# A change to a kernel

A Trainium2 kernel in Tile. Each change is traced through the code before it is run; then its result is given, and at the end why.

## The reference

~~~python
import math
import jax, jax.numpy as jnp
from jax import lax
import numpy as np
D_MODEL = 1024
BATCH = 1
SEQ = 4096
DEPTH = 1
D_HYENA = 768
D_LRU = 768
D_MIX = D_HYENA + D_LRU
N_HYENA_GROUPS = 12
N_LRU_HEADS = 12
LRU_HEAD_DIM = D_LRU // N_LRU_HEADS
D_IN = 4 * D_HYENA + 2 * D_LRU
HYENA_SHORT_CONV = 3
LRU_CONV = 4
FILTER_EMB_DIM = 33
FILTER_BANDS = (FILTER_EMB_DIM - 1) // 2
FILTER_HIDDEN = 64
FILTER_TARGET = 1e-2
FAST_DECAY_PCT = 0.3
SLOW_DECAY_PCT = 1.5
MIN_DECAY = math.log(FILTER_TARGET) / FAST_DECAY_PCT
MAX_DECAY = math.log(FILTER_TARGET) / SLOW_DECAY_PCT
LRU_C = 8.0
EPS = 1e-6
kernel_name = "hymba_hyena_rglru_bidir_block"
def _rmsnorm(x, g):
    xf = x.astype(jnp.float32)
    y = xf * lax.rsqrt(jnp.mean(xf * xf, axis=-1, keepdims=True) + EPS)
    return (y * g.astype(jnp.float32)).astype(x.dtype)
def _dwconv(u, w, b, pad_lo, pad_hi):
    L = u.shape[1]
    up = jnp.pad(u, ((0, 0), (pad_lo, pad_hi), (0, 0)))
    y = b
    for k in range(w.shape[0]):
        y = y + up[:, k:k + L, :] * w[k]
    return y
def _hyena_filter(L, w1, b1, f1, w2, b2, f2, w3, b3, f3, w4):
    f32 = jnp.float32
    t = jnp.linspace(0.0, 1.0, L, dtype=f32)[:, None]
    w = (2.0 * math.pi / L) * jnp.arange(L, dtype=f32)[:, None]
    f = jnp.linspace(1e-4, FILTER_BANDS - 1, FILTER_BANDS, dtype=f32)[None, :]
    z = jnp.concatenate([t, jnp.cos(w * f), -jnp.sin(w * f)], axis=-1)
    h = jnp.sin(f1.astype(f32) * (z @ w1.astype(f32) + b1.astype(f32)))
    h = jnp.sin(f2.astype(f32) * (h @ w2.astype(f32) + b2.astype(f32)))
    h = jnp.sin(f3.astype(f32) * (h @ w3.astype(f32) + b3.astype(f32)))
    h = h @ w4.astype(f32)
    deltas = jnp.linspace(MIN_DECAY, MAX_DECAY, D_HYENA, dtype=f32)
    window = jnp.exp(-t * jnp.abs(deltas)[None, :])
    h_fwd = h[:, :D_HYENA] * window
    h_bwd = h[:, D_HYENA:] * window
    k = jnp.concatenate([h_fwd, jnp.zeros((1, D_HYENA), f32), h_bwd[:0:-1]], axis=0)
    return k / (jnp.sum(jnp.abs(k), axis=0, keepdims=True) + EPS)
def _fft_conv(u, k):
    L = u.shape[1]
    U = jnp.fft.rfft(u, n=2 * L, axis=1)
    K = jnp.fft.rfft(k, n=2 * L, axis=0)
    return jnp.fft.irfft(U * K[None], n=2 * L, axis=1)[:, :L]
def _lin_comb(c1, c2):
    a1, b1 = c1
    a2, b2 = c2
    return a1 * a2, a2 * b1 + b2
def _rglru_dir(xb, wa, ba, wx, bx, lam):
    B, L, _ = xb.shape
    xh = xb.reshape(B, L, N_LRU_HEADS, LRU_HEAD_DIM)
    r = jax.nn.sigmoid(jnp.einsum('blhi,hij->blhj', xh, wa).reshape(B, L, D_LRU) + ba)
    i = jax.nn.sigmoid(jnp.einsum('blhi,hij->blhj', xh, wx).reshape(B, L, D_LRU) + bx)
    log_a = -LRU_C * r * jax.nn.softplus(-lam)
    a = jnp.exp(log_a)
    mult = jnp.sqrt(-jnp.expm1(2.0 * log_a))
    mult = mult.at[:, 0].set(1.0)
    _, h = lax.associative_scan(_lin_comb, (a, mult * (i * xb)), axis=1)
    return h
def setup_inputs(seed: int = 0) -> dict:
    key = jax.random.key(seed)
    ks = iter(jax.random.split(key, 40))
    f32 = jnp.float32
    def nrm(shape, scale):
        return jax.random.normal(next(ks), shape, f32) * scale
    x = jax.random.normal(next(ks), (BATCH, SEQ, D_MODEL), f32)
    a_c = jax.random.uniform(next(ks), (DEPTH, 2, D_LRU), f32, 0.9, 0.999)
    a_base = a_c ** (1.0 / LRU_C)
    lru_lam = jnp.log(a_base) - jnp.log1p(-a_base)
    return {
        "x": x,
        "norm_g": 1.0 + nrm((DEPTH, D_MODEL), 0.02),
        "w_in": nrm((DEPTH, D_MODEL, D_IN), D_MODEL ** -0.5),
        "hy_conv_w": nrm((DEPTH, HYENA_SHORT_CONV, 3 * D_HYENA), HYENA_SHORT_CONV ** -0.5),
        "hy_conv_b": nrm((DEPTH, 3 * D_HYENA), 0.02),
        "flt_w1": nrm((DEPTH, FILTER_EMB_DIM, FILTER_HIDDEN), FILTER_EMB_DIM ** -0.5),
        "flt_b1": nrm((DEPTH, FILTER_HIDDEN), 0.02),
        "flt_f1": 1.0 + nrm((DEPTH, FILTER_HIDDEN), 0.02),
        "flt_w2": nrm((DEPTH, FILTER_HIDDEN, FILTER_HIDDEN), FILTER_HIDDEN ** -0.5),
        "flt_b2": nrm((DEPTH, FILTER_HIDDEN), 0.02),
        "flt_f2": 1.0 + nrm((DEPTH, FILTER_HIDDEN), 0.02),
        "flt_w3": nrm((DEPTH, FILTER_HIDDEN, FILTER_HIDDEN), FILTER_HIDDEN ** -0.5),
        "flt_b3": nrm((DEPTH, FILTER_HIDDEN), 0.02),
        "flt_f3": 1.0 + nrm((DEPTH, FILTER_HIDDEN), 0.02),
        "flt_w4": nrm((DEPTH, FILTER_HIDDEN, 2 * D_HYENA), FILTER_HIDDEN ** -0.5),
        "hy_skip": nrm((DEPTH, D_HYENA), 0.5),
        "lru_conv_w": nrm((DEPTH, LRU_CONV, D_LRU), LRU_CONV ** -0.5),
        "lru_conv_b": nrm((DEPTH, D_LRU), 0.02),
        "lru_wa": nrm((DEPTH, 2, N_LRU_HEADS, LRU_HEAD_DIM, LRU_HEAD_DIM), LRU_HEAD_DIM ** -0.5),
        "lru_ba": nrm((DEPTH, 2, D_LRU), 0.02),
        "lru_wx": nrm((DEPTH, 2, N_LRU_HEADS, LRU_HEAD_DIM, LRU_HEAD_DIM), LRU_HEAD_DIM ** -0.5),
        "lru_bx": nrm((DEPTH, 2, D_LRU), 0.02),
        "lru_lam": lru_lam,
        "hy_out_g": 1.0 + nrm((DEPTH, D_HYENA), 0.02),
        "lru_out_g": 1.0 + nrm((DEPTH, D_LRU), 0.02),
        "w_out": nrm((DEPTH, D_MIX, D_MODEL), D_MIX ** -0.5),
        "final_g": 1.0 + nrm((D_MODEL,), 0.02),
    }
def reference(x, norm_g, w_in, hy_conv_w, hy_conv_b, flt_w1, flt_b1, flt_f1,
              flt_w2, flt_b2, flt_f2, flt_w3, flt_b3, flt_f3, flt_w4, hy_skip,
              lru_conv_w, lru_conv_b, lru_wa, lru_ba, lru_wx, lru_bx, lru_lam,
              hy_out_g, lru_out_g, w_out, final_g):
    f32 = jnp.float32
    L = x.shape[1]
    for l in range(DEPTH):
        xn = _rmsnorm(x, norm_g[l])
        proj = jnp.einsum('bld,de->ble', xn, w_in[l]).astype(f32)
        o = 0
        hy_in = proj[..., o:o + 3 * D_HYENA]; o += 3 * D_HYENA
        hy_gate = proj[..., o:o + D_HYENA]; o += D_HYENA
        lru_in = proj[..., o:o + D_LRU]; o += D_LRU
        lru_gate = proj[..., o:o + D_LRU]
        hy = _dwconv(hy_in, hy_conv_w[l].astype(f32), hy_conv_b[l].astype(f32), 1, 1)
        v = hy[..., :D_HYENA]
        x0 = hy[..., D_HYENA:2 * D_HYENA]
        x1 = hy[..., 2 * D_HYENA:]
        kfilt = _hyena_filter(L, flt_w1[l], flt_b1[l], flt_f1[l], flt_w2[l], flt_b2[l],
                              flt_f2[l], flt_w3[l], flt_b3[l], flt_f3[l], flt_w4[l])
        u = v * x1
        y_hy = x0 * (_fft_conv(u, kfilt) + hy_skip[l].astype(f32) * u)
        xb = _dwconv(lru_in, lru_conv_w[l].astype(f32), lru_conv_b[l].astype(f32), 1, 2)
        h_f = _rglru_dir(xb, lru_wa[l, 0].astype(f32), lru_ba[l, 0].astype(f32),
                         lru_wx[l, 0].astype(f32), lru_bx[l, 0].astype(f32),
                         lru_lam[l, 0].astype(f32))
        h_b = _rglru_dir(xb[:, ::-1], lru_wa[l, 1].astype(f32), lru_ba[l, 1].astype(f32),
                         lru_wx[l, 1].astype(f32), lru_bx[l, 1].astype(f32),
                         lru_lam[l, 1].astype(f32))[:, ::-1]
        y_lru = h_f + h_b
        y_cat = jnp.concatenate([
            _rmsnorm(y_hy, hy_out_g[l]) * jax.nn.silu(hy_gate),
            _rmsnorm(y_lru, lru_out_g[l]) * jax.nn.silu(lru_gate)], axis=-1)
        y = jnp.einsum('ble,ed->bld', y_cat.astype(x.dtype), w_out[l])
        x = x + y.astype(x.dtype)
    return _rmsnorm(x, final_g)
_drawn_inputs = setup_inputs
def setup_inputs(seed=0):
    import zlib
    import numpy as np
    out = dict(_drawn_inputs(seed))
    spreads = {}
    factors = {'norm_g': 3.19,
     'hy_conv_b': 4.44,
     'flt_b1': 8.0,
     'flt_f1': 8.0,
     'flt_b2': 8.0,
     'flt_f2': 8.0,
     'flt_b3': 8.0,
     'flt_f3': 64.0,
     'lru_ba': 25.488,
     'lru_bx': 23.331,
     'hy_out_g': 35.928,
     'lru_out_g': 33.237,
     'final_g': 7.85}
    for name, (base, spread) in spreads.items():
        noise = np.random.default_rng([zlib.crc32(name.encode()), seed]).standard_normal(out[name].shape)
        drawn = base * np.exp(spread * noise) if base else spread * noise
        out[name] = __import__('jax').numpy.asarray(drawn.astype(out[name].dtype))
    for name, factor in factors.items():
        out[name] = (out[name] * factor).astype(out[name].dtype)
    return out
~~~

## The kernel

This version passes the check below.

~~~python
import itertools
import math
from contextlib import ExitStack
import numpy as np
import concourse.bass as bass
import concourse.tile as tile
from concourse import mybir
from concourse.masks import make_identity
from concourse._compat import with_exitstack
F32 = mybir.dt.float32
F32R = mybir.dt.float32r
AF = mybir.ActivationFunctionType
ALU = mybir.AluOpType
PSUM = bass.MemoryType.PSUM
DRAM = bass.MemoryType.DRAM
P = 128
L = 4096
D = 1024
C = 768
CB = C // P
KT = D // P
TC = 512
NCH = L // TC
NX = 12
S3 = 0.85
AHEAD = 3
EPS = 1e-6
TWO_PI = 2.0 * math.pi
CW1 = 6.28125
CW2 = float(np.float32(np.floor((TWO_PI - CW1) * 2.0 ** 22) / 2.0 ** 22))
CW3 = float(np.float32(TWO_PI - CW1 - CW2))
MAGIC = 1.5 * 2.0 ** 23
PI_LO = 3.1415925
def shape_constants():
    f = np.float32
    t = np.linspace(0.0, 1.0, L, dtype=f)
    w = f(2.0 * math.pi / L) * np.arange(L, dtype=f)
    bands = np.linspace(1e-4, 15, 16, dtype=f)
    ang = (w[:, None] * bands[None, :]).astype(f).astype(np.float64)
    z = np.concatenate([t[:, None], np.cos(ang), -np.sin(ang)], 1).astype(f)
    zf = np.zeros((P, L), f)
    zf[:33] = z.T
    zf[64:97, 1:] = z[:0:-1].T
    tn = np.zeros((P, 64), f)
    tn[:64] = -t.reshape(64, 64)
    trev = np.ones(L, f)
    trev[1:] = t[:0:-1]
    tn[64:] = -trev.reshape(64, 64)
    lo, hi = math.log(1e-2) / 0.3, math.log(1e-2) / 1.5
    absd = np.abs(np.linspace(lo, hi, C, dtype=f))[None, :]
    pp = np.arange(128)[:, None].astype(np.float64)
    k1 = np.arange(64)[None, :].astype(np.float64)
    fa = np.zeros((128, 128))
    fa[:, :64] = np.cos(TWO_PI * pp * k1 / 128)
    fa[:, 64:] = -np.sin(TWO_PI * pp * k1 / 128)
    fa[:, 64] = np.cos(math.pi * pp[:, 0])
    j = np.arange(64)
    tb = np.zeros((128, 65, 128))
    ib = np.zeros((128, 65, 128))
    for k in range(65):
        th = TWO_PI * ((j[:, None] * (k + 128 * j[None, :])) % 8192) / 8192
        c, s = np.cos(th), np.sin(th)
        if k == 0 or k == 64:
            r = 0 if k == 0 else 64
            tb[r:r + 64, k, :64] = c
            tb[r:r + 64, k, 64:] = -s
        else:
            tb[:64, k, :64] = c
            tb[:64, k, 64:] = -s
            tb[64:, k, :64] = s
            tb[64:, k, 64:] = c
        wre = np.concatenate([c.T, s.T], 1)
        wim = np.concatenate([-s.T, c.T], 1)
        if k == 0:
            wre[:, 64:] = 0
            wim[:, 64:] = 0
        if k == 64:
            wre = np.concatenate([np.zeros((64, 64)), c.T], 1)
            wim = np.concatenate([np.zeros((64, 64)), -s.T], 1)
        ib[:64, k], ib[64:, k] = wre, wim
    p64 = np.arange(64)[None, :].astype(np.float64)
    kk = np.arange(64)[:, None].astype(np.float64)
    fi = np.zeros((128, 64))
    fi[:64] = 2 * np.cos(TWO_PI * kk * p64 / 128) / 8192
    fi[0] = 1.0 / 8192
    fi[64:] = -2 * np.sin(TWO_PI * kk * p64 / 128) / 8192
    fi[64] = np.cos(math.pi * p64[0]) / 8192
    return dict(c_zf=zf, c_tn=tn, c_absd=absd.astype(f), c_fa=fa.astype(f), c_tb=tb.astype(f),
                c_ib=ib.astype(f), c_fi=fi.astype(f))
@with_exitstack
def tile_hymba_block(ctx: ExitStack, tc: tile.TileContext, a: dict, out: bass.AP, dbg=None):
    nc = tc.nc
    dram = ctx.enter_context(tc.tile_pool(name="dram", bufs=1, space=DRAM))
    cst = ctx.enter_context(tc.tile_pool(name="cst", bufs=1))
    xs = [[dram.tile([P, 2, TC], F32, name=f"xs{n}_{kt}") for kt in range(KT)] for n in range(NCH)]
    xb_d = [dram.tile([P, L], F32, name=f"xbd{b}") for b in range(CB)]
    ut_d = dram.tile([L, C], F32, name="utd")
    x0_d = [dram.tile([P, L], F32, name=f"x0d{b}") for b in range(CB)]
    y_d = [[dram.tile([P, L], F32, name=f"yd{r}_{b}") for b in range(CB)] for r in range(2)]
    yf_d = [dram.tile([P, L], F32, name=f"yfd{b}") for b in range(CB)]
    s_d = [dram.tile([2, CB, P, TC], F32, name=f"sd{n}") for n in range(NCH)]
    ef_d = dram.tile([2, 64, 64, C], F32, name="efd")
    eu_d = dram.tile([2, 64, 64, C], F32, name="eud")
    ey_d = dram.tile([2, 64, 64, C], F32, name="eyd")
    ident = cst.tile([P, P], F32, name="ident")
    make_identity(nc, ident)
    ones = cst.tile([P, 1], F32, name="ones")
    nc.vector.memset(ones, 1.0)
    epsb = cst.tile([P, 1], F32, name="epsb")
    nc.vector.memset(epsb, EPS)
    rn = cst.tile([P, CB], F32, name="rn")
    main = ctx.enter_context(tc.tile_pool(name="main", bufs=1))
    psctx = ExitStack()
    pcfg = dict(pool=psctx.enter_context(tc.tile_pool(name="psa", bufs=1, space=PSUM)), mm=2, aux=2)
    right = ExitStack()
    xpool = right.enter_context(tc.tile_pool(name="xpool", bufs=1, side="right"))
    NW = 10
    def mm_ps():
        return pcfg["pool"].tile([P, TC], F32, name="mm", bufs=pcfg["mm"])
    def aux_ps():
        return pcfg["pool"].tile([P, 2, 512], F32, name="aux", bufs=pcfg["aux"])
    blocks = lambda ap: ap.rearrange("(b c) -> b c", c=P)
    rows2 = lambda ap: ap.rearrange("d (b c) -> (d b) c", c=P)
    groups = [
        [("ng", blocks(a["norm_g"][0]), 8), ("lcw", rows2(a["lru_conv_w"][0]), 24), ("lcb", blocks(a["lru_conv_b"][0]), 6),
         ("hcw", rows2(a["hy_conv_w"][0]), 54), ("hcb", blocks(a["hy_conv_b"][0]), 18)],
        [("ba", rows2(a["lru_ba"][0]), 12), ("bx", rows2(a["lru_bx"][0]), 12), ("lam", rows2(a["lru_lam"][0]), 12),
         ("hog", blocks(a["hy_out_g"][0]), 6), ("log", blocks(a["lru_out_g"][0]), 6)]
        + [(n, a["flt_" + n], 1) for n in ("b1", "f1", "b2", "f2", "b3", "f3")],
    ]
    par = {}
    def load_params(gi, eng):
        rows = cst.tile([P, P], F32, name="rows", bufs=2)
        nc.vector.memset(rows, 0.0)
        cols = cst.tile([P, P], F32, name=f"cols{gi}")
        r0 = 0
        for name, src, n in groups[gi]:
            w = src.shape[-1]
            for q in range(0, P, w):
                eng.dma_start(rows[r0:r0 + n, q:q + w], src)
            par[name] = (cols, r0)
            r0 += n
        ps = aux_ps()[:, 0, 0:P]
        nc.tensor.transpose(ps, rows, ident)
        nc.vector.tensor_copy(cols, ps)
    def prm(name, i):
        t, c0 = par[name]
        return t[:, c0 + i:c0 + i + 1]
    half_b = cst.tile([P, 24], F32, name="half_b")
    sp4 = cst.tile([P, 12], F32, name="sp4")
    nsp4 = cst.tile([P, 12], F32, name="nsp4")
    fb = cst.tile([P, 3], F32, name="fb")
    def derived_params():
        nc.vector.tensor_scalar(half_b, par["ba"][0][:, 0:24], 0.5, None, op0=ALU.mult)
        for li in range(3):
            nc.vector.tensor_tensor(fb[:, li:li + 1], prm(f"b{li + 1}", 0), prm(f"f{li + 1}", 0), ALU.mult)
        t = lambda n: cst.tile([P, 12], F32, name="sp_" + n)
        lam = par["lam"][0][:, par["lam"][1]:par["lam"][1] + 12]
        e = t("e")
        nc.scalar.activation(e, lam, AF.Abs)
        nc.scalar.activation(e, e, AF.Exp, scale=-1.0)
        s = t("s")
        nc.vector.tensor_scalar(s, e, 2.0, None, op0=ALU.add)
        nc.vector.reciprocal(s, s)
        nc.vector.tensor_tensor(s, e, s, ALU.mult)
        s2 = t("s2")
        nc.vector.tensor_tensor(s2, s, s, ALU.mult)
        acc = t("acc")
        nc.vector.memset(acc, 1.0 / 17)
        for k in range(15, 0, -2):
            nc.vector.tensor_tensor(acc, acc, s2, ALU.mult)
            nc.vector.tensor_scalar(acc, acc, 1.0 / k, None, op0=ALU.add)
        nc.vector.tensor_tensor(acc, acc, s, ALU.mult)
        nc.vector.tensor_scalar(e, lam, -1.0, 0.0, op0=ALU.mult, op1=ALU.max)
        nc.vector.scalar_tensor_tensor(acc, acc, 2.0, e, op0=ALU.mult, op1=ALU.add)
        nc.vector.tensor_scalar(sp4, acc, 4.0, None, op0=ALU.mult)
        nc.vector.tensor_scalar(nsp4, acc, -4.0, None, op0=ALU.mult)
    halo = cst.tile([P, 24, 3], F32, name="halo")
    nc.gpsimd.memset(halo, 0.0)
    def phase_x():
        tiles = []
        with tc.tile_pool(name="xp", bufs=1, side="right") as xp:
            for n in range(NCH):
                xt = [xp.tile([P, D], F32, name="xt", bufs=4) for _ in range(4)]
                ss = xp.tile([P, 4], F32, name="ss", bufs=2)
                for q in range(4):
                    t0 = n * TC + q * P
                    nc.sync.dma_start(xt[q], a["x"][0, t0:t0 + P, :])
                    sq = xp.tile([P, D], mybir.dt.bfloat16, name="sq", bufs=1)
                    nc.scalar.activation(sq, xt[q], AF.Square, accum_out=ss[:, q:q + 1])
                rt = xp.tile([P, 4], F32, name="rt", bufs=2)
                nc.scalar.activation(rt, ss, AF.Sqrt, bias=epsb, scale=1.0 / D)
                nc.vector.reciprocal(rt, rt)
                for q in range(4):
                    nc.vector.tensor_scalar(xt[q], xt[q], rt[:, q:q + 1], None, op0=ALU.mult)
                chunk = []
                for kt in range(KT):
                    ps = pcfg["pool"].tile([P, TC], F32, name="xt", bufs=1)
                    for q in range(4):
                        nc.tensor.transpose(ps[:, q * P:(q + 1) * P], xt[q][:, kt * P:(kt + 1) * P], ident)
                    g = prm("ng", kt)
                    x = xpool.tile([P, 2, TC], F32R, name="x", bufs=NX)
                    nc.scalar.activation(x[:, 0], ps, AF.Copy, scale=g)
                    nc.vector.scalar_tensor_tensor(x[:, 1], ps, g, x[:, 0].bitcast(F32), op0=ALU.mult, op1=ALU.subtract)
                    nc.sync.dma_start(xs[n][kt], x.bitcast(F32))
                    chunk.append(x)
                yield n, chunk
    def load_x(n):
        chunk = []
        for kt in range(KT):
            x = xpool.tile([P, 2, TC], F32R, name="x", bufs=NX)
            nc.sync.dma_start(x.bitcast(F32), xs[n][kt])
            chunk.append(x)
        return chunk
    def load_w(e):
        stg = xpool.tile([P, KT, P], F32, name="s4", bufs=2)
        nc.sync.dma_start(stg, a["w_in"][0][:, e * P:(e + 1) * P].rearrange("(k p) e -> p k e", p=P))
        w = main.tile([P, 2, KT, P], F32R, name="w", bufs=NW)
        nc.vector.tensor_copy(w[:, 0], stg)
        nc.vector.tensor_tensor(w[:, 1], stg, w[:, 0].bitcast(F32), ALU.subtract)
        return w
    def inproj(es, chunks=None):
        get = lambda n: load_x(n) if chunks is None else next(chunks)[1]
        nxt = get(0)
        wt = {e: load_w(e) for e in es}
        for n in range(NCH):
            x = nxt
            for i, e in enumerate(es):
                if i == AHEAD and n + 1 < NCH:
                    nxt = get(n + 1)
                w = wt[e]
                ps = mm_ps()
                for kt in range(KT):
                    nc.tensor.matmul(ps, lhsT=w[:, 0, kt, :], rhs=x[kt][:, 0], start=kt == 0, stop=False)
                    nc.tensor.matmul(ps, lhsT=w[:, 0, kt, :], rhs=x[kt][:, 1], start=False, stop=False)
                    nc.tensor.matmul(ps, lhsT=w[:, 1, kt, :], rhs=x[kt][:, 0], start=False, stop=kt == KT - 1)
                consume(n, e, ps)
                yield
        if chunks is not None:
            for _ in chunks:
                pass
    def conv(n, hi, ps, w, b):
        K = len(w)
        last = n == NCH - 1
        R = xpool.tile([P, TC + 8], F32, name="raw", bufs=2)
        nc.gpsimd.tensor_copy(R[:, 0:K - 1], halo[:, hi, 0:K - 1])
        nc.scalar.activation(R[:, K - 1:K - 1 + TC], ps, AF.Copy)
        if last:
            nc.gpsimd.memset(R[:, K - 1 + TC:TC + 2 * K - 3], 0.0)
        else:
            nc.gpsimd.tensor_copy(halo[:, hi, 0:K - 1], R[:, TC:TC + K - 1])
        skip = K - 2 if n == 0 else 0
        N = TC + (K - 2 if last else 0)
        y = xpool.tile([P, TC + 8], F32, name="cv", bufs=3)
        nc.scalar.activation(y[:, :N], R[:, 0:N], AF.Identity, scale=w[0], bias=b)
        for k in range(1, K):
            nc.vector.scalar_tensor_tensor(y[:, :N], R[:, k:k + N], w[k], y[:, :N], op0=ALU.mult, op1=ALU.add)
        return y, skip, N, n * TC - (K - 2)
    def store_conv(res, dst):
        y, skip, N, t0 = res
        nc.sync.dma_start(dst[:, t0 + skip:t0 + N], y[:, skip:N])
    hold = {}
    def store_u(b, res):
        y, skip, N, t0 = res
        dst = ut_d[:, b * P:(b + 1) * P]
        ps = pcfg["pool"].tile([P, 4, P], F32, name="tp", bufs=1)
        for q in range(4):
            nc.tensor.transpose(ps[:, q, :], y[:, q * P:(q + 1) * P], ident)
        th = xpool.tile([P, 4, P], F32, name="ut", bufs=2)
        nc.scalar.activation(th, ps, AF.Copy)
        if skip:
            nc.sync.dma_start(dst[0:P - 1], th[1:, 0, :])
            nc.sync.dma_start(dst[P - 1:4 * P - 1].rearrange("(q t) c -> t q c", t=P), th[:, 1:, :])
        else:
            nc.sync.dma_start(dst[t0:t0 + TC].rearrange("(q t) c -> t q c", t=P), th)
        if N > TC:
            ps = pcfg["pool"].tile([P, 4, P], F32, name="tp", bufs=1)
            nc.tensor.transpose(ps[0:1, 0, :], y[:, TC:TC + 1], ident)
            th = xpool.tile([P, 4, P], F32, name="ut", bufs=2)
            nc.scalar.activation(th[0:1, 0], ps[0:1, 0], AF.Copy)
            nc.sync.dma_start(dst[L - 1:L], th[0:1, 0])
    def consume(n, e, ps):
        if 24 <= e < 30:
            i = e - 24
            store_conv(conv(n, 18 + i, ps, [prm("lcw", 6 * k + i) for k in range(4)], prm("lcb", i)), xb_d[i])
        elif e < 18:
            r = conv(n, e, ps, [prm("hcw", 18 * k + e) for k in range(3)], prm("hcb", e))
            if e < 6:
                hold[e] = r
            elif e < 12:
                store_conv(r, x0_d[e - 6])
            else:
                y, N = r[0], r[2]
                nc.vector.tensor_tensor(y[:, :N], y[:, :N], hold.pop(e - 12)[0][:, :N], ALU.mult)
                store_u(e - 12, r)
        else:
            g = xpool.tile([P, TC + 8], F32, name="cv", bufs=3)
            nc.scalar.activation(g[:, :TC], ps, AF.Silu)
            r, i = (0, e - 18) if e < 24 else (1, e - 30)
            nc.sync.dma_start(s_d[n][r, i], g[:, :TC])
    def phase_lru():
        T = 1024
        NT = L // T
        with tc.tile_pool(name="lru", bufs=1) as lp:
            for b in range(CB):
                wg = lp.tile([P, 4, P], F32, name="wg")
                nc.gpsimd.memset(wg, 0.0)
                for d in range(2):
                    for gi, nm in enumerate(("lru_wa", "lru_wx")):
                        for hh in range(2):
                            nc.sync.dma_start(wg[64 * hh:64 * hh + 64, 2 * d + gi, 64 * hh:64 * hh + 64],
                                              a[nm][0, d, 2 * b + hh])
                for d in range(2):
                    c = d * CB + b
                    col = lambda t: t[:, c:c + 1]
                    order = list(range(NT)) if d == 0 else list(range(NT - 1, -1, -1))
                    prev = None
                    for pair in (order[0:2], order[2:4]):
                        part = []
                        for n in pair:
                            sl = slice(n * T, (n + 1) * T)
                            xb = lp.tile([P, T], F32, name="xb", bufs=2)
                            nc.sync.dma_start(xb, xb_d[b][:, sl])
                            aa = lp.tile([P, T], F32, name="aa", bufs=3)
                            bb = lp.tile([P, T], F32, name="bb", bufs=3)
                            th = lp.tile([P, T], F32, name="th", bufs=2)
                            m2 = lp.tile([P, T], F32, name="m2", bufs=2)
                            for gi, t in enumerate((th, bb)):
                                ps = aux_ps()
                                for h in range(2):
                                    nc.tensor.matmul(ps[:, h], lhsT=wg[:, 2 * d + gi, :], rhs=xb[:, h * 512:(h + 1) * 512],
                                                     start=True, stop=True)
                                nc.scalar.activation(t, ps.rearrange("p h t -> p (h t)"), AF.Tanh, scale=0.5,
                                                     bias=half_b[:, 12 * gi + c:12 * gi + c + 1])
                            nc.scalar.activation(aa, th, AF.Exp, scale=col(nsp4), bias=col(nsp4))
                            nc.scalar.activation(th, th, AF.Tanh, scale=col(sp4), bias=col(sp4))
                            nc.vector.tensor_tensor(m2, aa, aa, ALU.mult)
                            nc.vector.scalar_tensor_tensor(m2, m2, 1.0, th, op0=ALU.add, op1=ALU.mult)
                            nc.vector.scalar_tensor_tensor(bb, bb, 1.0, xb, op0=ALU.add, op1=ALU.mult)
                            part.append((n, sl, aa, bb, m2))
                            yield
                        for _, _, _, _, m2 in part:
                            nc.scalar.activation(m2, m2, AF.Sqrt, scale=0.25)
                        for n, sl, aa, bb, m2 in part:
                            if n == order[0]:
                                f = 0 if d == 0 else T - 1
                                nc.vector.memset(m2[:, f:f + 1], 0.5)
                            nc.vector.tensor_tensor(bb, bb, m2, ALU.mult)
                            if d == 0:
                                ini = 0.0 if prev is None else prev[:, T - 1:T]
                                nc.vector.tensor_tensor_scan(bb, aa, bb, ini, op0=ALU.mult, op1=ALU.add)
                                nc.sync.dma_start(yf_d[b][:, sl], bb)
                            else:
                                hf = lp.tile([P, T], F32, name="hf", bufs=1)
                                nc.sync.dma_start(hf, yf_d[b][:, sl])
                                ini = 0.0 if prev is None else prev[:, 0:1]
                                nc.vector.tensor_tensor_scan(bb[:, ::-1], aa[:, ::-1], bb[:, ::-1], ini,
                                                             op0=ALU.mult, op1=ALU.add)
                                nc.vector.tensor_tensor(hf, hf, bb, ALU.add)
                                nc.sync.dma_start(y_d[1][b][:, sl], hf)
                            prev = bb
                        yield
    NH = 384
    def hv(t):
        return t[:, :, 0:NH]
    def cv2(t):
        return t.rearrange("p (h c) -> p h c", h=2)
    def phase_filter():
        with ExitStack() as st:
            hid = []
            for i in range(2):
                t = main.tile([P, 2, KT, P], F32R, name="w", bufs=NW).bitcast(F32).rearrange("p a b c -> p (a b c)")
                nc.sync.dma_start(t, a["c_zf"][:, i * 2048:(i + 1) * 2048])
                hid.append(t)
            yield
            with tc.tile_pool(name="flm", bufs=1) as fm:
                T = 1024
                for li, (nm, kk_) in enumerate((("w1", 33), ("w2", 64), ("w3", 64))):
                    wb = fm.tile([P, P], F32, name="b" + nm)
                    nc.vector.memset(wb, 0.0)
                    nc.sync.dma_start(wb[0:kk_, 0:64], a["flt_" + nm][0])
                    nc.sync.dma_start(wb[64:64 + kk_, 64:], a["flt_" + nm][0])
                    for n in range(L // T):
                        hc = hid[n // 2][:, n % 2 * T:(n % 2 + 1) * T]
                        ps = aux_ps()
                        for q in range(2):
                            nc.tensor.matmul(ps[:, q], lhsT=wb, rhs=hc[:, q * 512:(q + 1) * 512], start=True, stop=True)
                        ar = fm.tile([P, T], F32, name="ar", bufs=2)
                        nc.scalar.activation(ar, ps.rearrange("p h t -> p (h t)"), AF.Identity, scale=prm(f"f{li + 1}", 0),
                                             bias=fb[:, li:li + 1])
                        kk = fm.tile([P, T], F32, name="kk", bufs=2)
                        nc.vector.tensor_scalar(kk, ar, 1.0 / TWO_PI, MAGIC, op0=ALU.mult, op1=ALU.add)
                        nc.vector.tensor_scalar(kk, kk, MAGIC, None, op0=ALU.subtract)
                        for cw in (CW1, CW2, CW3):
                            nc.vector.scalar_tensor_tensor(ar, kk, -cw, ar, op0=ALU.mult, op1=ALU.add)
                        nc.vector.tensor_scalar(ar, ar, PI_LO, -PI_LO, op0=ALU.min, op1=ALU.max)
                        nc.scalar.activation(hc, ar, AF.Sin)
                        yield
                nc.vector.memset(hid[0][64:, 0:1], 0.0)
            fw = st.enter_context(tc.tile_pool(name="flt", bufs=1))
            w4 = fw.tile([P, C], F32, name="w4")
            nc.sync.dma_start(w4[0:64, :], a["flt_w4"][0, :, 0:C])
            nc.sync.dma_start(w4[64:, :], a["flt_w4"][0, :, C:2 * C])
            absd = fw.tile([P, C], F32, name="absd")
            nc.sync.dma_start(absd, a["c_absd"].partition_broadcast(P)[:, 0, :])
            tn = fw.tile([P, 64], F32, name="tn")
            nc.sync.dma_start(tn, a["c_tn"])
            fa = fw.tile([P, P], F32, name="fa")
            nc.sync.dma_start(fa, a["c_fa"])
            lhs = []
            for i in range(3):
                t = fw.tile([P, 2, 64], F32, name=f"lh{i}")
                nc.gpsimd.memset(t, 0.0)
                lhs.append(t)
            hv3 = [t.rearrange("k (p j) -> k p j", j=64) for t in hid]
            ev = ef_d.rearrange("r k j c -> (r k) j c")
            JB = 1
            kw = fw.tile([P, JB + 1, C], F32, name="kw", bufs=2)
            nc.vector.memset(kw[:, JB, :], 0.0)
            for grp in list(range(1, 64 // JB)) + [0]:
                for jj in range(JB):
                    j = grp * JB + jj
                    lh = lhs[j % 3]
                    for i in range(2):
                        for q in range(2):
                            nc.gpsimd.tensor_copy(lh[64 * i:64 * i + 64, i, 32 * q:32 * q + 32],
                                                  hv3[q][64 * i:64 * i + 64, :, j])
                    win = fw.tile([P, C], F32, name="win", bufs=2)
                    nc.scalar.activation(win, absd, AF.Exp, scale=tn[:, j:j + 1])
                    ps = aux_ps()
                    for h in range(2):
                        nc.tensor.matmul(ps[:, h, :NH], lhsT=lh.rearrange("k h p -> k (h p)"), rhs=w4[:, h * NH:(h + 1) * NH],
                                         start=True, stop=True)
                    nc.vector.tensor_tensor(cv2(kw[:, jj]), hv(ps), cv2(win), ALU.mult)
                kn = fw.tile([P, JB + 1, C], F32, name="kw", bufs=2)
                acc = kn[:, JB, :]
                nc.vector.tensor_reduce(acc, kw.rearrange("p j c -> p c j"), axis=mybir.AxisListType.X, op=ALU.add,
                                        apply_absolute_value=True)
                if grp == 0:
                    pn = aux_ps()[:, 0, 0:CB]
                    for b in range(CB):
                        nc.tensor.matmul(pn[:, b:b + 1], lhsT=acc[:, b * P:(b + 1) * P], rhs=ones, start=True, stop=True)
                    nc.vector.tensor_scalar(rn, pn, EPS, None, op0=ALU.add)
                    nc.vector.reciprocal(rn, rn)
                    skr = fw.tile([P, C], F32, name="win", bufs=2)[0:1]
                    nc.sync.dma_start(skr, a["hy_skip"])
                    pr = aux_ps()
                    for h in range(2):
                        nc.tensor.matmul(pr[0:1, h, :NH], lhsT=ones, rhs=acc[:, h * NH:(h + 1) * NH], start=True, stop=True)
                    nc.vector.scalar_tensor_tensor(cv2(skr), hv(pr)[0:1], EPS, cv2(skr), op0=ALU.add, op1=ALU.mult)
                    nc.vector.tensor_tensor(kw[0:1, 0, :], kw[0:1, 0, :], skr, ALU.add)
                stg = fw.tile([P, JB, C], F32, name="stg", bufs=2)
                for jj in range(JB):
                    ps = aux_ps()
                    for h in range(2):
                        nc.tensor.matmul(ps[:, h, :NH], lhsT=fa, rhs=kw[:, jj, h * NH:(h + 1) * NH], start=True, stop=True)
                    nc.scalar.activation(cv2(stg[:, jj]), hv(ps), AF.Copy)
                nc.sync.dma_start(ev[:, grp * JB:(grp + 1) * JB, :], stg)
                kw = kn
                yield 0.8
    def phase_u():
        JB = 2
        with tc.tile_pool(name="uu", bufs=1) as up:
            f0 = up.tile([P, P], F32, name="f0")
            nc.sync.dma_start(f0[0:64], a["c_fa"][0:64])
            nc.sync.dma_start(f0[64:], a["c_fa"][0:64])
            fu = up.tile([P, 2, P], F32R, name="fu")
            nc.vector.tensor_copy(fu[:, 0], f0)
            nc.vector.tensor_tensor(fu[:, 1], f0, fu[:, 0].bitcast(F32), ALU.subtract)
            ev = eu_d.rearrange("r k j c -> (r k) j c")
            uv = ut_d.rearrange("(p j) c -> p j c", j=64)
            for g in range(64 // JB):
                ui = up.tile([64, JB, C], F32, name="uin", bufs=3)
                nc.sync.dma_start(ui, uv[:, g * JB:(g + 1) * JB, :])
                t = up.tile([P, JB, C], F32R, name="ut", bufs=2)
                nc.vector.tensor_copy(t[0:64], ui)
                nc.vector.tensor_tensor(t[64:], ui, t[0:64].bitcast(F32), ALU.subtract)
                stg = up.tile([P, JB, C], F32, name="ustg", bufs=3)
                for j in range(JB):
                    ps = aux_ps()
                    for h in range(2):
                        for w in range(2):
                            nc.tensor.matmul(ps[:, h, :NH], lhsT=fu[:, w], rhs=t[:, j, h * NH:(h + 1) * NH],
                                             start=w == 0, stop=w == 1)
                    nc.scalar.activation(cv2(stg[:, j]), hv(ps), AF.Copy)
                nc.sync.dma_start(ev[:, g * JB:(g + 1) * JB, :], stg)
                yield 3.0
    sgn = cst.tile([P, 1], F32, name="sgn")
    nc.vector.memset(sgn[0:64], -1.0)
    nc.vector.memset(sgn[64:], 1.0)
    def phase_mid():
        with tc.tile_pool(name="mid", bufs=1) as mp:
            def load(src, s, name):
                t = mp.tile([P, C], F32, name=name, bufs=3)
                nc.sync.dma_start(t, src[:, s].rearrange("r j c -> r j c"))
                return t
            def tabs(k):
                r = []
                for nm in ("c_tb", "c_ib"):
                    t = mp.tile([P, P], F32, name=nm, bufs=3)
                    nc.sync.dma_start(t, a[nm][:, k, :])
                    r.append(t)
                return r
            def dft(w, t):
                ps = aux_ps()
                for h in range(2):
                    nc.tensor.matmul(ps[:, h, :NH], lhsT=w, rhs=t[:, h * NH:(h + 1) * NH], start=True, stop=True)
                return hv(ps)
            def spectrum(ef, eu, tb):
                ph = dft(tb, ef)
                ha = mp.tile([P, C], F32, name="ha", bufs=2)
                hb = mp.tile([P, C], F32, name="hb", bufs=2)
                nc.scalar.activation(cv2(ha)[0:64], ph[0:64], AF.Copy)
                nc.vector.tensor_copy(cv2(ha)[64:], ph[0:64])
                nc.scalar.activation(cv2(hb)[64:], ph[64:], AF.Copy)
                nc.scalar.activation(cv2(hb)[0:64], ph[64:], AF.Copy)
                pu = dft(tb, eu)
                us = mp.tile([P, C], F32, name="us", bufs=2)
                nc.scalar.activation(cv2(us)[0:64], pu[64:], AF.Copy)
                nc.vector.tensor_copy(cv2(us)[64:], pu[0:64])
                r = mp.tile([P, C], F32, name="r", bufs=2)
                nc.vector.tensor_tensor(cv2(r), pu, cv2(ha), ALU.mult)
                nc.gpsimd.tensor_tensor(us, us, hb, ALU.mult)
                nc.vector.scalar_tensor_tensor(r, us, sgn, r, op0=ALU.mult, op1=ALU.add)
                return r
            def inverse(terms, s):
                ps = aux_ps()
                for h in range(2):
                    for m, (w, t) in enumerate(terms):
                        nc.tensor.matmul(ps[:, h, :NH], lhsT=w, rhs=t[:, h * NH:(h + 1) * NH], start=m == 0,
                                         stop=m == len(terms) - 1)
                o = mp.tile([P, C], F32, name="o", bufs=2)
                nc.scalar.activation(cv2(o), hv(ps), AF.Copy)
                nc.sync.dma_start(ey_d[:, s].rearrange("r j c -> r j c"), o)
            pend = None
            for k in range(64):
                ef, eu = load(ef_d, k, "ef"), load(eu_d, k, "eu")
                terms = []
                for kk in ((0, 64) if k == 0 else (k,)):
                    tb, ib = tabs(kk)
                    terms.append((ib, spectrum(ef, eu, tb)))
                    yield 1.5
                if pend is not None:
                    inverse(*pend)
                yield 1.5
                pend = (terms, k)
            inverse(*pend)
    def phase_iy():
        JB = 16
        with tc.tile_pool(name="iy", bufs=1) as ip:
            fi = ip.tile([P, 64], F32, name="fi")
            nc.sync.dma_start(fi, a["c_fi"])
            ev = ey_d.rearrange("r k j c -> (r k) j c")
            for b in range(CB):
                y = ip.tile([P, L], F32, name="yh", bufs=2)
                nc.sync.dma_start(y, x0_d[b])
                for g in range(64 // JB):
                    ps = aux_ps().rearrange("p h (j q) -> p (h j) q", q=64)
                    for j in range(JB):
                        if j % 8 == 0:
                            e = ip.tile([P, 8, P], F32, name="e", bufs=5)
                            j0 = g * JB + j
                            nc.sync.dma_start(e, ev[:, j0:j0 + 8, b * P:(b + 1) * P])
                        nc.tensor.matmul(ps[:, j, :], lhsT=e[:, j % 8, :], rhs=fi, start=True, stop=True)
                    v = y.rearrange("c (p j) -> c p j", j=64)[:, :, g * JB:(g + 1) * JB]
                    nc.vector.scalar_tensor_tensor(v, ps.rearrange("c j p -> c p j"), rn[:, b:b + 1], v,
                                                   op0=ALU.mult, op1=ALU.mult)
                    yield 5.5
                nc.sync.dma_start(y_d[0][b], y)
    def phase_out():
        T = 256
        with tc.tile_pool(name="oa", bufs=1) as oa, tc.tile_pool(name="ob", bufs=1, side="right") as ob:
            gfin = ob.tile([P, D], F32, name="gfin")
            nc.sync.dma_start(gfin, a["final_g"].partition_broadcast(P))
            wos = []
            for i in range(2 * CB):
                stg = ob.tile([P, D], F32, name="ostg", bufs=2)
                nc.sync.dma_start(stg, a["w_out"][0, i * P:(i + 1) * P, :])
                g = prm("hog", i) if i < CB else prm("log", i - CB)
                w = (main.tile([P, 2, KT, P], F32R, name="w", bufs=NW) if i < NW
                     else ob.tile([P, 2, KT, P], F32R, name=f"w{i}")).rearrange("p h k e -> p h (k e)")
                nc.scalar.activation(w[:, 0], stg, AF.Copy, scale=g)
                nc.vector.scalar_tensor_tensor(w[:, 1], stg, g, w[:, 0].bitcast(F32), op0=ALU.mult, op1=ALU.subtract)
                wos.append(w)
            for m in range(L // T):
                os_ = []
                for q in range(2):
                    o = ob.tile([P, D], F32, name="o", bufs=4)
                    nc.sync.dma_start(o, a["x"][0, m * T + q * P:m * T + (q + 1) * P, :])
                    os_.append(o)
                for r in range(2):
                    S = oa.tile([P, CB, T], F32, name="S", bufs=2)
                    y = oa.tile([P, CB, T], F32, name="y", bufs=2)
                    t0 = m * T % TC
                    nc.sync.dma_start(S, s_d[m * T // TC][r].rearrange("i p t -> p i t")[:, :, t0:t0 + T])
                    for b in range(CB):
                        nc.sync.dma_start(y[:, b, :], y_d[r][b][:, m * T:(m + 1) * T])
                    nc.vector.tensor_tensor(S, S, y, ALU.mult)
                    nc.scalar.activation(y, y, AF.Square)
                    A = oa.tile([P, 2, CB, T], F32R, name="A", bufs=2)
                    nc.scalar.activation(A[:, 0], S, AF.Copy)
                    nc.vector.tensor_tensor(A[:, 1], S, A[:, 0].bitcast(F32), ALU.subtract)
                    sy = oa.tile([P, T], F32, name="sy", bufs=2)
                    nc.vector.tensor_reduce(sy, y.rearrange("p b t -> p t b"), axis=mybir.AxisListType.X, op=ALU.add)
                    pss = mm_ps()[:, 0:2]
                    for q in range(2):
                        nc.tensor.matmul(pss[:, q:q + 1], lhsT=sy[:, q * P:(q + 1) * P], rhs=ones, start=True, stop=True)
                    rr = ob.tile([P, 2], F32, name="rr", bufs=4)
                    nc.scalar.activation(rr, pss, AF.Sqrt, scale=1.0 / C, bias=epsb)
                    nc.vector.reciprocal(rr, rr)
                    for q in range(2):
                        ps = aux_ps()
                        for h in range(2):
                            sl = slice(h * 512, (h + 1) * 512)
                            for b in range(CB):
                                w = wos[r * CB + b]
                                ht, lt = A[:, 0, b, q * P:(q + 1) * P], A[:, 1, b, q * P:(q + 1) * P]
                                nc.tensor.matmul(ps[:, h], lhsT=ht, rhs=w[:, 0, sl], start=b == 0, stop=False)
                                nc.tensor.matmul(ps[:, h], lhsT=ht, rhs=w[:, 1, sl], start=False, stop=False)
                                nc.tensor.matmul(ps[:, h], lhsT=lt, rhs=w[:, 0, sl], start=False, stop=b == CB - 1)
                        o = os_[q]
                        nc.vector.scalar_tensor_tensor(o, ps.rearrange("p h c -> p (h c)"), rr[:, q:q + 1], o,
                                                       op0=ALU.mult, op1=ALU.add)
                for q in range(2):
                    o = os_[q]
                    sq = ob.tile([P, D], F32, name="osq", bufs=2)
                    fs = ob.tile([P, 1], F32, name="fs", bufs=4)
                    nc.scalar.activation(sq, o, AF.Square, accum_out=fs)
                    nc.scalar.activation(fs, fs, AF.Sqrt, scale=1.0 / D, bias=epsb)
                    nc.vector.reciprocal(fs, fs)
                    nc.vector.scalar_tensor_tensor(sq, o, fs, gfin, op0=ALU.mult, op1=ALU.mult)
                    nc.sync.dma_start(out[0, m * T + q * P:m * T + (q + 1) * P, :], sq)
    uvp = lambda i: [i, 12 + i]
    def weave(*streams):
        st = [[g, n, 0.0] for g, n in streams]
        while st:
            x = min(st, key=lambda v: v[2] / v[1])
            try:
                w = next(x[0])
                x[2] += 1.0 if w is None else w
            except StopIteration:
                st.remove(x)
    flt = phase_filter()
    p1 = inproj([24, 25, 26, 27, 28, 29] + uvp(0), phase_x())
    load_params(0, nc.gpsimd)
    for _ in range(4):
        next(p1)
    load_params(1, nc.sync)
    derived_params()
    next(flt)
    weave((itertools.islice(p1, 20), 20), (itertools.islice(flt, 12), 12))
    weave((p1, 40), (flt, 32 * 1.6))
    weave((inproj(uvp(1) + uvp(2) + uvp(3) + uvp(4) + uvp(5)), 80), (phase_lru(), 72))
    psctx.close()
    pcfg.update(pool=psctx.enter_context(tc.tile_pool(name="psb", bufs=1, space=PSUM)), mm=2, aux=3)
    weave((itertools.chain(inproj(list(range(6, 12)) + [18, 19, 20]), inproj([21, 22, 23] + list(range(30, 36)))), 144),
          (itertools.chain(phase_u(), phase_mid(), phase_iy()), (32 * 3.0 + 64 * 3.0 + 24 * 5.5) * S3))
    right.close()
    phase_out()
    psctx.close()
    if dbg:
        for name, dst in dbg.items():
            src = dict(x0=x0_d, xb=xb_d, yh=y_d[0], yl=y_d[1])[name]
            for b in range(CB):
                nc.sync.dma_start(dst[b * P:(b + 1) * P], src[b])
_INS = ['x', 'norm_g', 'w_in', 'hy_conv_w', 'hy_conv_b', 'flt_w1', 'flt_b1', 'flt_f1', 'flt_w2', 'flt_b2', 'flt_f2',
        'flt_w3', 'flt_b3', 'flt_f3', 'flt_w4', 'hy_skip', 'lru_conv_w', 'lru_conv_b', 'lru_wa', 'lru_ba', 'lru_wx',
        'lru_bx', 'lru_lam', 'hy_out_g', 'lru_out_g', 'w_out', 'final_g']
def kernel(**inputs):
    import concourse.bacc as _bacc
    from concourse.bass_utils import run_bass_kernel_spmd as _run
    nc = _bacc.Bacc("TRN2", target_bir_lowering=False, num_devices=1)
    arrays, args = {}, {}
    given = {name: np.ascontiguousarray(inputs[name]) for name in _INS}
    given.update(shape_constants())
    for name, v in given.items():
        arrays[f"in_{name}_dram"] = v
        args[name] = nc.dram_tensor(f"in_{name}_dram", v.shape, mybir.dt.from_np(v.dtype), kind="ExternalInput").ap()
    out = nc.dram_tensor("out_0_dram", (1, L, D), F32, kind="ExternalOutput").ap()
    with tile.TileContext(nc, schedule_with_timeline_sim=True) as tc:
        tile_hymba_block(tc, args, out)
    r = _run(nc, [arrays], core_ids=[0])
    return r.results[0]["out_0_dram"]
~~~

## The check

Each version is built for the chip and then run in the instruction-level simulator with its race detector on. The run must end, and the outputs must be finite and agree with the reference within bounds. A version can fail by a data race, a semaphore race, a deadlock, NaN or inf, wrong values, a read of memory that it has not written, or a refusal by the build. The simulator fills memory that was never written with NaN and refuses most reads of bytes that still belong to an earlier tile. Tile gives a tile its slot at its first write; tiles of one tag take their slots in the order in which the code first writes them, while other ready work may be reordered; a deadlock over slots is found when the kernel is built.

## Change 1, to the kernel above

~~~diff
--- before.py
+++ after.py
@@ -20,9 +20,13 @@
 CB = C // P
 KT = D // P
 TC = 512
+KH = 4
 NCH = L // TC
-NX = 12
-S3 = 0.85
+NX = 8
+S3 = 1.1
+WU = 1.5
+WM = 0.27
+WI = 2.8
 AHEAD = 3
 EPS = 1e-6
 TWO_PI = 2.0 * math.pi
@@ -92,7 +96,7 @@
     nc = tc.nc
     dram = ctx.enter_context(tc.tile_pool(name="dram", bufs=1, space=DRAM))
     cst = ctx.enter_context(tc.tile_pool(name="cst", bufs=1))
-    xs = [[dram.tile([P, 2, TC], F32, name=f"xs{n}_{kt}") for kt in range(KT)] for n in range(NCH)]
+    xs = [[dram.tile([P, KH, TC], F32, name=f"xs{n}_{h}") for h in range(KT // KH)] for n in range(NCH)]
     xb_d = [dram.tile([P, L], F32, name=f"xbd{b}") for b in range(CB)]
     ut_d = dram.tile([L, C], F32, name="utd")
     x0_d = [dram.tile([P, L], F32, name=f"x0d{b}") for b in range(CB)]
@@ -111,7 +115,7 @@
     rn = cst.tile([P, CB], F32, name="rn")
     main = ctx.enter_context(tc.tile_pool(name="main", bufs=1))
     psctx = ExitStack()
-    pcfg = dict(pool=psctx.enter_context(tc.tile_pool(name="psa", bufs=1, space=PSUM)), mm=2, aux=2)
+    pcfg = dict(pool=psctx.enter_context(tc.tile_pool(name="psa", bufs=1, space=PSUM)), mm=2, aux=2, hi=0)
     right = ExitStack()
     xpool = right.enter_context(tc.tile_pool(name="xpool", bufs=1, side="right"))
     NW = 10
@@ -177,6 +181,14 @@
         nc.vector.tensor_scalar(nsp4, acc, -4.0, None, op0=ALU.mult)
     halo = cst.tile([P, 24, 3], F32, name="halo")
     nc.gpsimd.memset(halo, 0.0)
+    def split_x(raw):
+        x = xpool.tile([P, 2, TC], F32R, name="x", bufs=NX)
+        if pcfg["hi"] == 0:
+            nc.gpsimd.tensor_copy(x[:, 0], raw)
+        else:
+            nc.scalar.activation(x[:, 0], raw, AF.Copy)
+        nc.vector.tensor_tensor(x[:, 1], raw, x[:, 0].bitcast(F32), ALU.subtract)
+        return x
     def phase_x():
         tiles = []
         with tc.tile_pool(name="xp", bufs=1, side="right") as xp:
@@ -199,18 +211,19 @@
                     for q in range(4):
                         nc.tensor.transpose(ps[:, q * P:(q + 1) * P], xt[q][:, kt * P:(kt + 1) * P], ident)
                     g = prm("ng", kt)
-                    x = xpool.tile([P, 2, TC], F32R, name="x", bufs=NX)
-                    nc.scalar.activation(x[:, 0], ps, AF.Copy, scale=g)
-                    nc.vector.scalar_tensor_tensor(x[:, 1], ps, g, x[:, 0].bitcast(F32), op0=ALU.mult, op1=ALU.subtract)
-                    nc.sync.dma_start(xs[n][kt], x.bitcast(F32))
-                    chunk.append(x)
+                    if kt % KH == 0:
+                        raw = xpool.tile([P, KH, TC], F32, name="xraw", bufs=2)
+                    nc.scalar.activation(raw[:, kt % KH], ps, AF.Copy, scale=g)
+                    chunk.append(split_x(raw[:, kt % KH]))
+                    if kt % KH == KH - 1:
+                        nc.sync.dma_start(xs[n][kt // KH], raw)
                 yield n, chunk
     def load_x(n):
         chunk = []
-        for kt in range(KT):
-            x = xpool.tile([P, 2, TC], F32R, name="x", bufs=NX)
-            nc.sync.dma_start(x.bitcast(F32), xs[n][kt])
-            chunk.append(x)
+        for h in range(KT // KH):
+            raw = xpool.tile([P, KH, TC], F32, name="xraw", bufs=2)
+            nc.sync.dma_start(raw, xs[n][h])
+            chunk += [split_x(raw[:, i]) for i in range(KH)]
         return chunk
     def load_w(e):
         stg = xpool.tile([P, KT, P], F32, name="s4", bufs=2)
@@ -252,7 +265,10 @@
         skip = K - 2 if n == 0 else 0
         N = TC + (K - 2 if last else 0)
         y = xpool.tile([P, TC + 8], F32, name="cv", bufs=3)
-        nc.scalar.activation(y[:, :N], R[:, 0:N], AF.Identity, scale=w[0], bias=b)
+        if pcfg["hi"] == 0:
+            nc.gpsimd.tensor_scalar(y[:, :N], R[:, 0:N], w[0], b, op0=ALU.mult, op1=ALU.add)
+        else:
+            nc.scalar.activation(y[:, :N], R[:, 0:N], AF.Identity, scale=w[0], bias=b)
         for k in range(1, K):
             nc.vector.scalar_tensor_tensor(y[:, :N], R[:, k:k + N], w[k], y[:, :N], op0=ALU.mult, op1=ALU.add)
         return y, skip, N, n * TC - (K - 2)
@@ -408,7 +424,7 @@
             fa = fw.tile([P, P], F32, name="fa")
             nc.sync.dma_start(fa, a["c_fa"])
             lhs = []
-            for i in range(3):
+            for i in range(2):
                 t = fw.tile([P, 2, 64], F32, name=f"lh{i}")
                 nc.gpsimd.memset(t, 0.0)
                 lhs.append(t)
@@ -420,7 +436,7 @@
             for grp in list(range(1, 64 // JB)) + [0]:
                 for jj in range(JB):
                     j = grp * JB + jj
-                    lh = lhs[j % 3]
+                    lh = lhs[j % 2]
                     for i in range(2):
                         for q in range(2):
                             nc.gpsimd.tensor_copy(lh[64 * i:64 * i + 64, i, 32 * q:32 * q + 32],
@@ -484,7 +500,7 @@
                                              start=w == 0, stop=w == 1)
                     nc.scalar.activation(cv2(stg[:, j]), hv(ps), AF.Copy)
                 nc.sync.dma_start(ev[:, g * JB:(g + 1) * JB, :], stg)
-                yield 3.0
+                yield WU
     sgn = cst.tile([P, 1], F32, name="sgn")
     nc.vector.memset(sgn[0:64], -1.0)
     nc.vector.memset(sgn[64:], 1.0)
@@ -539,10 +555,10 @@
                 for kk in ((0, 64) if k == 0 else (k,)):
                     tb, ib = tabs(kk)
                     terms.append((ib, spectrum(ef, eu, tb)))
-                    yield 1.5
+                    yield WM
                 if pend is not None:
                     inverse(*pend)
-                yield 1.5
+                yield WM
                 pend = (terms, k)
             inverse(*pend)
     def phase_iy():
@@ -565,7 +581,7 @@
                     v = y.rearrange("c (p j) -> c p j", j=64)[:, :, g * JB:(g + 1) * JB]
                     nc.vector.scalar_tensor_tensor(v, ps.rearrange("c j p -> c p j"), rn[:, b:b + 1], v,
                                                    op0=ALU.mult, op1=ALU.mult)
-                    yield 5.5
+                    yield WI
                 nc.sync.dma_start(y_d[0][b], y)
     def phase_out():
         T = 256
@@ -652,9 +668,9 @@
     weave((p1, 40), (flt, 32 * 1.6))
     weave((inproj(uvp(1) + uvp(2) + uvp(3) + uvp(4) + uvp(5)), 80), (phase_lru(), 72))
     psctx.close()
-    pcfg.update(pool=psctx.enter_context(tc.tile_pool(name="psb", bufs=1, space=PSUM)), mm=2, aux=3)
+    pcfg.update(pool=psctx.enter_context(tc.tile_pool(name="psb", bufs=1, space=PSUM)), mm=2, aux=3, hi=1)
     weave((itertools.chain(inproj(list(range(6, 12)) + [18, 19, 20]), inproj([21, 22, 23] + list(range(30, 36)))), 144),
-          (itertools.chain(phase_u(), phase_mid(), phase_iy()), (32 * 3.0 + 64 * 3.0 + 24 * 5.5) * S3))
+          (itertools.chain(phase_u(), phase_mid(), phase_iy()), (32 * WU + 129 * WM + 24 * WI) * S3))
     right.close()
     phase_out()
     psctx.close()
~~~

### Trace

1. Hunks in order.
   - Constants: `KH = 4`, `NX` 12→8, `S3` 0.85→1.1, new weights `WU`, `WM`, `WI`.
   - `xs`: per chunk, two DRAM tiles `[P, 4, TC]` instead of eight `[P, 2, TC]`.
   - `pcfg` gains `hi=0`.
   - New `split_x`: fills tag `x` from a raw fp32 slice, on GpSimd or ScalarE, then VectorE.
   - `phase_x`, `load_x`: new tag `xraw` (bufs 2); DRAM holds raw values rather than hi/lo pairs.
   - `conv`: the first tap moves to `gpsimd.tensor_scalar` while `hi` is 0.
   - `lhs`: three tiles to two, index `j % 2`.
   - Yields in `phase_u`, `phase_mid`, `phase_iy`: new weights. Third weave: `hi=1`, new total.

2. SBUF space. `x` was 12 × 2·512·4 = 49152 B per partition. It is now 8 × 4096 = 32768 B, plus `xraw` 2 × 4·512·4 = 16384 B, which gives 49152 B. `xpool` is unchanged in size, and `lhs` drops 512 B. PSUM tags do not change. Space closes.

3. Bytes of `xs` and `xraw`. In `phase_x`, kt=0 makes `raw`, and kt=0..3 write `raw[:, 0..3]` through `nc.scalar.activation(raw[:, kt % KH], ps, AF.Copy, scale=g)`. At kt=3 `nc.sync.dma_start(xs[n][kt // KH], raw)` stores all four slices to `xs[n][0]`. kt=4 makes a second tile, and kt=7 stores `xs[n][1]`. `load_x` reads h=0,1 in the same order and appends i=0..3, so `chunk[kt]` is kt=4h+i. Every reload belongs to an `inproj` created after `p1` is exhausted, and the `for _ in chunks` drain finishes `phase_x` by then. Written before read, with equal shapes.

4. Values in `split_x`. `x[:, 0]` is `raw` converted to F32R, and `x[:, 1]` is `raw - x[:, 0].bitcast(F32)`. The old code formed `ps*g` and subtracted the hi part in one instruction; now `ps*g` is first stored as fp32. This costs at most an fp32 rounding. The three matmul products are unchanged. Does the GpSimd copy round to F32R as ScalarE does? The Trainium skill's GPSIMD page says the ordinary elementwise path computes in fp32, so writing F32R is an output conversion; the skill does not describe that conversion further. Both operands are in SBUF, so the rule against GpSimd touching PSUM is kept: `ps` is read only by ScalarE. This remains a small uncertainty, not a failure.

5. Does `NX = 8` deadlock? A chunk holds all eight slots, and `if i == AHEAD` calls `get(n + 1)` before the matmuls of i=3 and later have been written. For n=0 of `p1`, x(1,0) needs slot 0, which is released after the i=7 matmul reading x(0,0). For a cycle, that matmul must wait on something behind x(1,0).
   - The i=7 matmul needs an `mm` slot (bufs 2), freed when `conv` of i=5 reads its `ps`.
   - That conv needs `raw` (bufs 2) and `cv` (bufs 3), freed by its own taps and store DMAs.
   - The held tile for e=0 is consumed by e=12 directly after it; the pairs from `uvp` are adjacent too.
   - None of these reads x(1,·).

   On GpSimd, the split copy stands before the conv copies in the code. Its first write gets a slot only when one is free, and other ready work can be reordered ahead, so the conv copies and taps need not stand behind it. The order within tag `x` is chunk by chunk, with every user of x(n) independent of x(n+1).

6. Does `xraw` add a cycle? Chunk n+1 uses exactly two tiles, equal to its bufs. They fill while x slots are busy, and wait only on `split_x` and, in `phase_x`, one store. The next pair is requested in chunk n+1 at i=3, after the first pair's splits in code order. In `phase_x` the single-buffer PSUM tag `xt` is freed by the copy into `raw`, without needing an x slot. A middle chunk, n=4, repeats the pattern; at n=7 no further load happens. All `es` lists have 8, 10, 9 and 9 entries, so i=3 always occurs. No cycle forms.

7. The first conv tap. `nc.gpsimd.tensor_scalar(y[:, :N], R[:, 0:N], w[0], b, ...)` computes w0·R + b, as Identity with scale and bias did. `R[:, 0:K-1]` comes from GpSimd's halo copy, and the rest from ScalarE. For N=512, columns 0..511 are written. On the last chunk with K=4, N=514, and columns 3..514 plus the memset at 515..516 cover tap 3's read through 516. The scalars are fp32 `[P,1]` columns in SBUF. The skill warns that consecutive Pool instructions do not synchronise cores, but producer and consumer here use the same partitions, hence the same core, and Tile tracks the dependency. The halo rewrite is untouched.

8. Two `lh` tiles. Order j=1..63, then 0. j=1 uses tile 1, j=2 tile 0, j=3 tile 1; j=62 uses tile 0, j=63 tile 1, j=0 tile 0. Each reuse waits for the matmul two trips back, by Tile's tracking. Each fill covers the same diagonal blocks `lh[64*i:64*i + 64, i, 0:64]`; the zeroed off-diagonal blocks are never overwritten. Closed.

9. The new weights move code order, so DRAM reads across streams need counting. Stream B totals 32·1.5 + 129·0.27 + 24·2.8 = 48 + 34.83 + 67.2 = 150.03, scaled to 165.03. `phase_mid` yields 65 + 64 = 129 times, matching the constant. `phase_iy` first runs on the `next` taken at B = 82.83, ratio 0.502, which requires inproj progress of at least 73 of 144 yields. Its first read of `x0_d` is `nc.sync.dma_start(y, x0_d[b])`. The last `x0_d` store is chunk 7, e=11: 7·9 = 63 yields precede chunk 7, and e=11 is its sixth entry, so yield 69. 69 is below 73, so all six `x0_d` tiles are written before the first read in code order. The margin is four yields, narrow but deterministic.

10. Other reads in that weave: `ut_d` is finished in the second weave; `ef_d` in the filter; `eu_d` and `ey_d` are written earlier in the same chain. `s_d` is read only in `phase_out`. The generators run after `pcfg.update`, so `hi=1` applies to them, and `hi=0` to all earlier traces. Closed.

11. Weighing. No fault was found. The riskiest access is `phase_iy`'s read of `x0_d`, closed by the count 69 < 73 from `(32 * WU + 129 * WM + 24 * WI) * S3`. The eight-slot x ring closes because x(n)'s matmuls never depend on x(n+1). The remaining doubt is GpSimd writing F32R, about which the skill gives little. The forecast is a pass.

Verdict before the run: it passes the check (chance of passing: 84 in 100).

### Result

The version passed the check.

## Why change 1 passed

A near version produced NaN or inf:

~~~text
NonfiniteError: x0d0_131 has 196736 nan elements, 37.5244140625%
~~~

From that version to this one (the hunks that bear on the fault; 7 others are left out):

~~~diff
--- before.py
+++ after.py
@@ -21,10 +21,11 @@
 KT = D // P
 TC = 512
+KH = 4
 NCH = L // TC
-NX = 12
-S3 = 1.0
-WU = 0.7
-WM = 0.15
-WI = 4
+NX = 8
+S3 = 1.1
+WU = 1.5
+WM = 0.27
+WI = 2.8
 AHEAD = 3
 EPS = 1e-6
@@ -656,5 +669,5 @@
     weave((inproj(uvp(1) + uvp(2) + uvp(3) + uvp(4) + uvp(5)), 80), (phase_lru(), 72))
     psctx.close()
-    pcfg.update(pool=psctx.enter_context(tc.tile_pool(name="psb", bufs=1, space=PSUM)), mm=2, aux=3)
+    pcfg.update(pool=psctx.enter_context(tc.tile_pool(name="psb", bufs=1, space=PSUM)), mm=2, aux=3, hi=1)
     weave((itertools.chain(inproj(list(range(6, 12)) + [18, 19, 20]), inproj([21, 22, 23] + list(range(30, 36)))), 144),
           (itertools.chain(phase_u(), phase_mid(), phase_iy()), (32 * WU + 129 * WM + 24 * WI) * S3))
~~~

The riskiest place is the order in which the last `weave` emits the `x0_d` stores and `phase_iy`'s `nc.sync.dma_start(y, x0_d[b])`. Tile orders a read behind writes already written in the code, so a load emitted before its stores gets unwritten bytes. This follows from the code and the simulator's NaN fill.

Passing version: `phase_iy` starts at 48 + 34.83 = 82.83 of (150.03)·1.1 = 165.033, ratio 0.502, so 73 of 144 projection yields are done. `x0_d[0]` gets its last chunk (n = 7, e = 6) at yield 7·9 + 1 = 64.

Near version: 22.4 + 19.35 = 41.75 of 137.75 is ratio 0.303, or 44 yields. Chunk 4's e = 6 is yield 37 and chunk 5's is 46, so five chunks are stored: 5·512 − 1 = 2559 columns. The missing 4096 − 2559 = 1537 columns times 128 partitions make 196736, exactly the message's count for `x0d0_131`. The lines `WU = 1.5`, `WM = 0.27`, `WI = 2.8` prevent that. The kernel before the change starts `phase_iy` at 289.5 of 357, after about 117 yields.

The trace in hindsight. Step 9 decided it, with the right mechanism. Its four-yield margin holds for all six tiles; the first load takes only `x0_d[0]`, whose last store is yield 64, so the margin there is nine.

False, without effect: step 1, "Third weave: `hi=1`": it is the fourth `weave` call. Step 10, "`ut_d` is finished in the second weave": it is the third, the one with `phase_lru()`.

The result settles, for the checker, the doubt in step 4 about GpSimd writing F32R, and the eight-slot ring of step 5, which leaned on Tile's freedom to reorder ready work. The chip was not run.

To carry over. When weights of interleaved generators change, compute how far the producer stream has got when the consumer's first DRAM load is emitted, because a load emitted before its stores is not ordered behind them.
